# A change to a kernel

A Trainium2 kernel in raw Bass. Each change is traced through the code before it is run; then its result is given, and at the end why.

## The inputs

From the reference program:

~~~python
D_MODEL = 2048
BATCH = 1
SEQ = 256
DEPTH = 2
CHUNK = 64
N_MIXERS = 3
N_RWKV = (DEPTH + 2) // N_MIXERS
N_RET = (DEPTH + 1) // N_MIXERS
N_MLSTM = DEPTH // N_MIXERS
NORM_EPS = 1e-6
RW_HEAD = 64
RW_HEADS = D_MODEL // RW_HEAD
RW_DECAY_LORA = max(32, int(round(1.8 * D_MODEL ** 0.5 / 32)) * 32)
RW_AAA_LORA = max(32, int(round(1.8 * D_MODEL ** 0.5 / 32)) * 32)
RW_MV_LORA = max(32, int(round(1.3 * D_MODEL ** 0.5 / 32)) * 32)
RW_GATE_LORA = max(32, int(round(0.6 * D_MODEL ** 0.8 / 32)) * 32)
RW_GN_EPS = 64e-5
RET_HEADS = 8
RET_DK = D_MODEL // RET_HEADS
RET_DV = 2 * D_MODEL // RET_HEADS
ROPE_BASE = 10000.0
ML_HEADS = 4
ML_DQK = D_MODEL // 2 // ML_HEADS
ML_DV = D_MODEL // ML_HEADS
ML_GATE_CAP = 15.0
D_FF = -(-8 * D_MODEL // (3 * 256)) * 256
kernel_name = 'hybrid_rwkv7_retention_mlstm_trunk'
F32 = jnp.float32
~~~

The reference program's inputs, by name, type and shape:

~~~text
x: float32 [1, 256, 2048]
positions: int32 [1, 256]
norm_mix: float32 [2, 2048]
norm_ffn: float32 [2, 2048]
norm_final: float32 [2048]
rw_mu: float32 [1, 6, 2048]
rw_w_rkv: float32 [1, 3, 2048, 2048]
rw_w0: float32 [1, 2048]
rw_w1: float32 [1, 2048, 96]
rw_w2: float32 [1, 96, 2048]
rw_a0: float32 [1, 2048]
rw_a1: float32 [1, 2048, 96]
rw_a2: float32 [1, 96, 2048]
rw_g1: float32 [1, 2048, 256]
rw_g2: float32 [1, 256, 2048]
rw_k_k: float32 [1, 2048]
rw_k_a: float32 [1, 2048]
rw_r_k: float32 [1, 32, 64]
rw_ln_w: float32 [1, 2048]
rw_ln_b: float32 [1, 2048]
rw_w_o: float32 [1, 2048, 2048]
rw_v0: float32 [1, 2048]
rw_v1: float32 [1, 2048, 64]
rw_v2: float32 [1, 64, 2048]
ret_w_in: float32 [1, 2048, 12288]
ret_gn_w: float32 [1, 4096]
ret_w_out: float32 [1, 4096, 2048]
ml_w_in: float32 [0, 2048, 6152]
ml_b_if: float32 [0, 8]
ml_hn_w: float32 [0, 2048]
ml_w_out: float32 [0, 2048, 2048]
ffn_w1: float32 [2, 2048, 5632]
ffn_w3: float32 [2, 2048, 5632]
ffn_w2: float32 [2, 5632, 2048]
~~~

## The kernel

This version passes the check below. Parts that the changes do not touch are left out, as marked.

~~~python
from contextlib import ExitStack
import numpy as np
import concourse.bass as bass
from concourse import mybir
ALU = mybir.AluOpType
ACT = mybir.ActivationFunctionType
AX_X = mybir.AxisListType.X
F32 = mybir.dt.float32
F32R = mybir.dt.float32r
I32 = mybir.dt.int32
P = 128
T = 256
D = 2048
DT = D // P
F = 5632
FT = F // P
CHUNK = 64
NC = T // CHUNK
LORA = 96
GLORA = 256
RET_HEADS = 8
RET_DK = D // RET_HEADS
RET_DV = 2 * D // RET_HEADS
# ... lines 24 to 27 left out
PAIRS = D // P
UNIT = 2048
# ... lines 30 to 47 left out
def shape_table():
# ... lines 49 to 53 left out
    half, s = p // 64, p % 64
# ... lines 55 to 57 left out
    put("head_ones", half[:, None] == half[None, :])
    put("ident2", s[:, None] == tt[None, :])
    pair = half[:, None] == np.arange(2)[None, :]
# ... lines 61 to 71 left out
def trunk_program(nc, x, positions, norm_mix, norm_ffn, norm_final, rw_mu, rw_w_rkv, rw_w0, rw_w1, rw_w2,
                  rw_a0, rw_a1, rw_a2, rw_g1, rw_g2, rw_k_k, rw_k_a, rw_r_k, rw_ln_w, rw_ln_b, rw_w_o,
                  ret_w_in, ret_gn_w, ret_w_out, ffn_w1, ffn_w3, ffn_w2, table, out):
    units = {}
    total = 0
    for name, n in (("decay", 2), ("rate", 2), ("key", 16), ("rec", 16), ("val", 16), ("gate", 4), ("rw_out", DT),
                    ("up0", 8 * UP_BLOCKS), ("down0", FT), ("ret", 12 * RET_HEADS), ("ret_out", 2 * DT),
                    ("up1", 8 * UP_BLOCKS), ("down1", FT)):
        units[name] = total
        total += n
    w1s = [ffn_w1[l].rearrange("(kt p) n -> p kt n", p=P) for l in range(2)]
    w3s = [ffn_w3[l].rearrange("(kt p) n -> p kt n", p=P) for l in range(2)]
    w2s = [ffn_w2[l].rearrange("(kt p) n -> p kt n", p=P) for l in range(2)]
    ret_in = ret_w_in[0].rearrange("(kt p) n -> p kt n", p=P)
    ret_out = ret_w_out[0].rearrange("(kt p) n -> p kt n", p=P)
# ... lines 87 to 89 left out
    KB = 1024
    def place(name, shape, offset, dtype=F32):
        return nc.alloc_sbuf_tensor_at(name, shape, dtype, offset=base + offset)
    x_res = place("x_res", [P, DT, T], 0)
    raw = place("raw", [P, 2, UNIT], 16 * KB)
    w_hi = place("w_hi", [P, 2, UNIT], 32 * KB, F32R)
    w_lo = place("w_lo", [P, 2, UNIT], 48 * KB, F32R)
# ... lines 97 to 113 left out
    x_rows = place("x_rows", [P, 2, D], zone)
    param_rows = place("param_rows", [P, PARAM_BLOCKS, P], zone + 16 * KB)
    out_rows = place("out_rows", [P, 2, D], zone)
# ... lines 117 to 136 left out
    solve_t = place("solve_t", [P, 1024], quad_at + 32 * KB)
    val_t = place("val_t", [P, 4, T], quad_at + 36 * KB)
    rk_t = place("rk_t", [P, 4, T], quad_at + 40 * KB)
    bonus = place("bonus", [P, DT, T], quad_at + 32 * KB)
    inv_at = quad_at + 64 * KB
    assert base + inv_at + 16 * KB <= nc.sbuf_usable_end
    prep_t = place("prep_t", [P, 4, T], inv_at)
    prep_x = place("prep_x", [P, 2, 4, T], inv_at + 4 * KB)
    b_wide = place("b_wide", [P, 2, NC, 2, 64], inv_at + 4 * KB)
    tri_rows = place("tri_rows", [P, 8, NC, 64], inv_at + 8 * KB)
    tri = place("tri", [P, 64, 64], inv_at)
    inv_t = place("inv_t", [P, PAIRS * NC, 64], inv_at)
    lora_hi = place("lora_hi", [P, 1, T], inv_at + 12 * KB, F32R)
    lora_lo = place("lora_lo", [P, 1, T], inv_at + 13 * KB, F32R)
    lora_mid = place("lora_mid", [P, 1, T], inv_at + 14 * KB)
    glora_hi = place("glora_hi", [P, 2, T], 96 * KB, F32R)
    glora_lo = place("glora_lo", [P, 2, T], 98 * KB, F32R)
    chunk_decay = place("chunk_decay", [P, PAIRS, NC], rvar_at)
    prep_inv = place("prep_inv", [P, 4, T], inv_at + 12 * KB)
    v_feat = place("v_feat", [P, DT, T], 64 * KB)
    y_all = place("y_all", [P, PAIRS, NC, 64], 80 * KB)
    scan_at = 32 * KB
    quad_wide = place("quad_wide", [P, 8, 4, 2, 64], scan_at)
    v_wide = place("v_wide", [P, 4, 2, 64], scan_at + 16 * KB)
    inv_wide = place("inv_wide", [P, 8, 2, 64], scan_at + 18 * KB)
    kbv_rows = place("kbv_rows", [P, 4, 2 * P + 64], scan_at + 22 * KB)
    state = place("state", [P, PAIRS, 64], scan_at + 27 * KB)
    mix_wide = place("mix_wide", [P, 4, 3, 2, 64], 96 * KB)
    x_stack = place("x_stack", [P, 2, 64], 102 * KB)
    u_stack = place("u_stack", [P, 2, 64], 102 * KB + 512)
    state_dec = place("state_dec", [P, 4, 64], 103 * KB)
    y_wide = place("y_wide", [P, 4, NC, 2, 64], inv_at)
    y_mean = place("y_mean", [P, 64], inv_at + 8 * KB)
    y_inv = place("y_inv", [P, 64], inv_at + 9 * KB)
    y_scale = place("y_scale", [P, 64, 2], inv_at + 10 * KB)
    att = place("att", [P, DT, T], 64 * KB)
    def const(name):
        c, n = TABLE_COLS[name]
        return tab[:, c:c + n]
    def param(name, tile):
        r, _ = PARAM_ROWS[name]
        return prm[:, r + tile:r + tile + 1]
    ident, ones = const("ident"), const("ones")
    with ExitStack() as ctx:
# ... lines 181 to 187 stand in the diff
        tables_in = sem("tables_in")
        rows_in = sem("rows_in")
        params_t = sem("params_t")
        params_ready = sem("params_ready")
        k_rest_ready = sem("k_rest_ready")
        x_turned = sem("x_turned")
        x_ready = sem("x_ready")
        norm_sq = sem("norm_sq")
        norm_stat = sem("norm_stat")
        norm_var = sem("norm_var")
        norm_eps_added = sem("norm_eps_added")
        norm_rstd = sem("norm_rstd")
        hn_ready = sem("hn_ready")
        hn_hi = sem("hn_hi")
        hn_lo = sem("hn_lo")
        up_free = sem("up_free")
        silu_done = sem("silu_done")
        hid_hi_done = sem("hid_hi_done")
        hid_lo_done = sem("hid_lo_done")
        out_turned = sem("out_turned")
        out_ready = sem("out_ready")
        out_stored = sem("out_stored")
        pos_in = sem("pos_in")
        decay_in = sem("decay_in")
        rope_step = sem("rope_step")
        rope_sin = sem("rope_sin")
        rope_ready = sem("rope_ready")
        rot_mul = sem("rot_mul")
        rot_done = sem("rot_done")
        v_evac = sem("v_evac")
        silu_g_done = sem("silu_g_done")
        scores_done = sem("scores_done")
        probs_done = sem("probs_done")
        y_done = sem("y_done")
        y_evac = sem("y_evac")
        mean_done = sem("mean_done")
        centred = sem("centred")
        y_sq = sem("y_sq")
        var_done = sem("var_done")
        y_eps_added = sem("y_eps_added")
        y_var = sem("y_var")
        y_rstd = sem("y_rstd")
        y_scaled = sem("y_scaled")
        gated = sem("gated")
# ... lines 232 to 253 stand in the diff
            for k in range(rows):
                a_hi, a_lo = xs(k)
                for f in range(-(-cols // P)):
                    c = slice(f * P, min((f + 1) * P, cols))
                    for m, (w, a) in enumerate(((hi, a_hi), (hi, a_lo), (lo, a_hi))):
                        mm = nc.tensor.matmul(tile_out(f), w[:, k, c], a,
                                              start=(first and k == 0 and m == 0 and f % 2 == 0),
                                              stop=(last and k == rows - 1 and m == 2), skip_group_check=True)
            mm.then_inc(unit_used, 1)
        def x_tiles(k0, pe=None, fill=None):
            def xs(k):
                if pe is not None and (k0 + k) % 4 == 0:
                    pe.wait_ge(hn_lo, 4 * fill + (k0 + k) // 4 + 1)
                return x_hi[:, k0 + k, :], x_lo[:, k0 + k, :]
            return xs
        def bank_tile(b, f):
            if isinstance(b, int):
                return acc[:, b + f // 2, T * (f % 2):T * (f % 2) + T]
            return acc[:, bass.ds(b + f // 2, 1), T * (f % 2):T * (f % 2) + T].rearrange("p a t -> p (a t)")
        def norm_bank(q):
            return 3 if q == norm_of["up1"] else 7
        def norm_act(act, q, early=None):
            for j in range(4):
                act.wait_ge(x_ready, 4 * q + j + 1)
                if j >= 2:
                    act.wait_ge(norm_stat, 4 * q + j - 1)
                nc.scalar.activation(work[:, j % 2], x_res[:, 4 * j:4 * j + 4], ACT.Square).then_inc(norm_sq, 1)
            if early is not None:
                early(0)
                early(1)
            act.wait_ge(norm_var, q + 1)
            nc.scalar.activation(rstd[:], rvar[:], ACT.Sqrt).then_inc(norm_rstd, 1)
        def norm_pe(pe, q):
            for j in range(4):
                pe.wait_ge(norm_sq, 4 * q + j + 1)
                for k in range(4):
                    mm = nc.tensor.matmul(acc[:, norm_bank(q), 0:T], ones, work[:, j % 2, k], start=(j == 0 and k == 0),
                                          stop=(j == 3 and k == 3))
                mm.then_inc(norm_stat, 1)
        def norm_dve(dve, q, early=None):
            if early is not None:
                early(0)
                early(1)
            dve.wait_ge(norm_stat, 4 * q + 4)
            nc.vector.tensor_scalar(rvar[:], acc[:, norm_bank(q), 0:T], 1.0 / D, NORM_EPS, ALU.mult,
# ... lines 299 to 308 left out
        def fill_act(act, i, before_group=None, after_group=None):
            for j in range(4):
# ... lines 311 to 313 left out
                nc.scalar.activation(x_hi[:, 4 * j:4 * j + 4], work[:, j % 2], ACT.Copy).then_inc(hn_hi, 1)
                if after_group is not None:
                    after_group(j)
        def fill_dve(dve, i, group, after_group=None):
            def low(j):
                dve.wait_ge(hn_hi, 4 * i + j + 1)
                nc.vector.tensor_tensor(x_lo[:, 4 * j:4 * j + 4], work[:, j % 2],
                                        x_hi[:, 4 * j:4 * j + 4].bitcast(F32), ALU.subtract).then_inc(hn_lo, 1)
# ... lines 322 to 331 left out
        def up_sp(sp, l):
            n0 = units[f"up{l}"]
            with sp.Fori(0, UP_BLOCKS) as i:
                for u in range(8):
                    w = (w1s, w3s)[u // 4][l]
                    load_unit(sp, n0 + u, w[:, 4 * (u % 4):4 * (u % 4) + 4, bass.ds(i * 512, 512)], (4, 512), off=8 * i)
        def up_act(act, l):
            n0 = units[f"up{l}"]
# ... lines 340 to 353 left out
            def silu(i):
                act.wait_ge(unit_used, 8 * i + n0 + 8)
                nc.scalar.activation(work[:, 0].rearrange("p a t -> p (a t)").rearrange("p (b s) -> p b s", b=2),
                                     acc[:, bass.ds((i % 2) * 4, 2), :], ACT.Silu).then_inc(silu_done, 1)
            def hidden_hi(i):
                act.wait_ge(up_free, UP_BLOCKS * l + 2 + i)
                nc.scalar.activation(hid_hi[:, bass.ds(4 * i, 4), :], work[:, 1], ACT.Copy).then_inc(hid_hi_done, 1)
# ... lines 361 to 363 left out
            split_hi(act, units[f"down{l}"])
            silu(UP_BLOCKS - 1)
            split_hi(act, units[f"down{l}"] + 1)
            hidden_hi(UP_BLOCKS - 1)
        def up_dve(dve, l):
            n0 = units[f"up{l}"]
# ... lines 370 to 380 left out
            def glu(i):
                dve.wait_ge(silu_done, UP_BLOCKS * l + 1 + i)
                dve.wait_ge(hid_lo_done, UP_BLOCKS * l + i)
                nc.vector.tensor_tensor(work[:, 1].rearrange("p a t -> p (a t)").rearrange("p (b s) -> p b s", b=2),
                                        acc[:, bass.ds((i % 2) * 4 + 2, 2), :],
                                        work[:, 0].rearrange("p a t -> p (a t)").rearrange("p (b s) -> p b s", b=2),
                                        ALU.mult).then_inc(up_free, 1)
            def hidden_lo(i):
                dve.wait_ge(hid_hi_done, UP_BLOCKS * l + 1 + i)
                nc.vector.tensor_tensor(hid_lo[:, bass.ds(4 * i, 4), :], work[:, 1],
                                        hid_hi[:, bass.ds(4 * i, 4), :].bitcast(F32),
                                        ALU.subtract).then_inc(hid_lo_done, 1)
# ... lines 393 to 395 left out
            split_lo(dve, units[f"down{l}"])
            glu(UP_BLOCKS - 1)
            split_lo(dve, units[f"down{l}"] + 1)
            hidden_lo(UP_BLOCKS - 1)
        def up_pe(pe, l, fill):
            n0 = units[f"up{l}"]
# ... lines 402 to 408 left out
        def out_sp(sp, stage, w, kt):
            for b in range(2):
                n0 = units[stage] + b * kt // 2
                with sp.Fori(0, kt // 4) as j:
                    for u in range(2):
                        load_unit(sp, n0 + u, w[:, bass.ds(4 * j + 2 * u, 2), 1024 * b:1024 * b + 1024], (2, 1024),
                                  off=2 * j)
        def out_act(act, stage, kt, early):
            for b in range(2):
                n0 = units[stage] + b * kt // 2
                with act.Fori(early if b == 0 else 0, kt // 4) as j:
                    for u in range(2):
                        split_hi(act, n0 + u, off=2 * j)
        def out_dve(dve, stage, kt, early, banks=(4, 0)):
            n0 = units[stage]
            def add(b):
                for g in range(2):
                    dve.wait_ge(unit_used, n0 + (b + 1) * kt // 2)
# ... lines 427 to 430 left out
            with dve.Fori(early, kt // 4) as j:
                for u in range(2):
                    split_lo(dve, n0 + u, off=2 * j)
            n1 = n0 + kt // 2
# ... lines 435 to 437 left out
            with dve.Fori(1, kt // 4) as j:
# ... lines 439 to 441 left out
        def out_pe(pe, stage, hi, lo, kt, before_block, before_last, banks=(4, 0), after_pair=()):
            for b in range(2):
                n0 = units[stage] + b * kt // 2
                bank = banks[b]
                def pair(j, first, last):
                    for u in range(2):
                        def xs(k):
                            if isinstance(j, int):
                                return hi[:, 4 * j + 2 * u + k, :], lo[:, 4 * j + 2 * u + k, :]
                            at = bass.ds(4 * j + 2 * u + k, 1)
# ... lines 452 to 463 left out
                with pe.Fori(done, kt // 4 - 1) as j:
# ... lines 465 to 467 left out
                pair(kt // 4 - 1, False, True)
        def down_pe(pe, l):
# ... lines 470 to 473 left out
            out_pe(pe, f"down{l}", hid_hi, hid_lo, FT, before_block,
# ... lines 475 to 478 left out
        for _ in range(3):
            e = 2.0 ** (7 - int(np.floor(np.log2(rest))))
            parts_2pi.append(float(np.floor(rest * e) / e))
            rest -= parts_2pi[-1]
        parts_2pi.append(float(np.float32(rest)))
        def rope_dve(dve):
            step = 0
            def then(ins):
                nonlocal step
                step += 1
                ins.then_inc(rope_step, 1)
                dve.wait_ge(rope_step, step)
            ang, turns, half = rot_b[:, 0], rot_b[:, 1], rot_c[:, 0]
            dve.wait_ge(pos_in, 16)
            then(nc.vector.tensor_copy(ang, pos_i[:]))
            then(nc.vector.tensor_scalar(ang, ang, const("inv_freq"), None, ALU.mult))
            then(nc.vector.tensor_scalar(turns, ang, 1.0 / TWO_PI, 1.5 * 2.0 ** 23, ALU.mult, ALU.add))
            then(nc.vector.tensor_scalar(turns, turns, 1.5 * 2.0 ** 23, None, ALU.subtract))
            for c in parts_2pi:
                then(nc.vector.scalar_tensor_tensor(out=ang, in0=turns, scalar=-c, in1=ang, op0=ALU.mult, op1=ALU.add))
            pi_below = 3.1415925
            then(nc.vector.tensor_scalar(ang, ang, pi_below, -pi_below, ALU.min, ALU.max))
            dve.wait_ge(rope_sin, 2)
            then(nc.vector.tensor_tensor(half, half, half, ALU.mult))
            nc.vector.tensor_scalar(cos[:], half, -2.0, 1.0, ALU.mult, ALU.add).then_inc(rope_ready, 1)
        rope_steps = 5 + len(parts_2pi)
        def rope_act(act):
            act.wait_ge(x_ready, 4 * (norm_of["ret"] + 1))
            act.dma_start(pos_i[:], positions.to_broadcast([P, T])).then_inc(pos_in, 16)
            c, n = TABLE_COLS["ret_decay"]
            act.dma_start(ret_decay[:], table[:, c:c + n].rearrange("p (h t) -> p h t", h=RET_HEADS)).then_inc(decay_in, 16)
            act.wait_ge(rope_step, rope_steps)
            nc.scalar.activation(sin[:], rot_b[:, 0], ACT.Sin).then_inc(rope_sin, 1)
            nc.scalar.activation(rot_c[:, 0], rot_b[:, 0], ACT.Sin, scale=0.5).then_inc(rope_sin, 1)
        n_ret = units["ret"]
        def ret_sp(sp):
            with sp.Fori(0, RET_HEADS) as h:
                off = 12 * h
                for u in range(4):
                    src = ret_in[:, 8 * (u % 2):8 * (u % 2) + 8, bass.ds(D * (u // 2) + RET_DK * h, RET_DK)]
                    load_unit(sp, n_ret + u, src, (8, RET_DK), off=off)
                for u in range(8):
                    src = ret_in[:, 4 * (u % 4):4 * (u % 4) + 4, bass.ds(2 * D * (1 + u // 4) + RET_DV * h, RET_DV)]
                    load_unit(sp, n_ret + 4 + u, src, (4, RET_DV), off=off)
# ... lines 523 to 529 stand in the diff
                    for tt in range(2):
                        c = slice(P * tt, P * tt + P)
                        for m, (a, w) in enumerate(((x_hi, hi), (x_lo, hi), (x_hi, lo))):
                            mm = nc.tensor.matmul(acc[:, 2 + tt, :], a[:, 4 * u + k, c], w[:, k, :],
                                                  start=(u == 0 and k == 0 and m == 0),
                                                  stop=(u == 3 and k == 3 and m == 2), skip_group_check=True)
                mm.then_inc(unit_used, 1)
            def outputs(h):
                pe.wait_ge(probs_done, 1 + h)
                pe.wait_ge(v_evac, 1 + h)
                pe.wait_ge(y_var, h)
                for f in range(4):
                    c = slice(P * f, P * f + P)
                    nc.tensor.matmul(bank_tile(6, f), v_rows[:, 0, c], probs[:, 0:T], start=(f % 2 == 0), stop=False,
                                     skip_group_check=True)
                    mm = nc.tensor.matmul(bank_tile(6, f)[:, P:T], v_rows[:, 1, c], probs[:, T:T + P], start=False,
                                          stop=True, skip_group_check=True)
                mm.then_inc(y_done, 1)
            def head_sum(h, ready, src, col, done):
                pe.wait_ge(ready, 1 + h)
                for f in range(4):
                    mm = nc.tensor.matmul(acc[:, 6, col:col + T], ones, src[:, f], start=(f == 0), stop=(f == 3),
                                          skip_group_check=True)
                mm.then_inc(done, 1)
            def scores(h):
                pe.wait_ge(rot_done, 1 + h)
                for jt in range(2):
                    for d in range(2):
                        mm = nc.tensor.matmul(acc[:, 7, T * jt:T + P * jt], qk_rot[:, 1, d, P * jt:P * jt + P],
                                              qk_rot[:, 0, d, P * jt:T], start=(jt == 0 and d == 0), stop=(d == 1),
                                              skip_group_check=True)
                mm.then_inc(scores_done, 1)
            def head(h, behind):
                off = 12 * h
                if behind:
                    pe.wait_ge(rot_done, h)
                for u in range(4):
                    xs = x_tiles(8 * (u % 2)) if behind else x_tiles(8 * (u % 2), pe, fill)
                    unit_product(pe, n_ret + u, (8, RET_DK), xs, lambda f: bank_tile(u // 2, f),
                                 u % 2 == 0, u % 2 == 1, off=off)
                if behind:
                    outputs(h - 1)
                values_unit(0, off)
                values_unit(1, off)
# ... lines 574 to 594 left out
        def ret_act(act):
# ... lines 596 to 599 left out
            def take_y(h):
                act.wait_ge(y_done, 1 + h)
                act.wait_ge(gated, h)
                nc.scalar.activation(two_banks(y_head[:]), acc[:, 6:8], ACT.Copy).then_inc(y_evac, 1)
# ... lines 604 to 609 left out
            def take_v(h):
                act.wait_ge(unit_used, n_ret + 8 + 12 * h)
                act.wait_ge(y_done, h)
                nc.scalar.activation(v_rows[:], acc[:, 2:4], ACT.Copy).then_inc(v_evac, 1)
            def high(h):
                act.wait_ge(gated, 1 + h)
                nc.scalar.activation(ret_hi[:, bass.ds(4 * h, 4), :], work[:, 1], ACT.Copy).then_inc(ret_hi_done, 1)
# ... lines 617 to 645 left out
            n_out = units["ret_out"]
# ... lines 647 to 657 left out
        def ret_dve(dve):
            def rotate(h, behind):
# ... lines 660 to 672 left out
                nc.vector.tensor_tensor(qk_rot[:, :, 0, :], rot_a, rot_b, ALU.subtract)
                nc.vector.tensor_tensor(qk_rot[:, :, 1, :], rot_c, rot_d, ALU.add).then_inc(rot_done, 1)
            def decay_scores(h):
                dve.wait_ge(scores_done, 1 + h)
                dve.wait_ge(y_done, h)
                d = ret_decay[:, bass.ds(h, 1), :].rearrange("p a t -> p (a t)")
# ... lines 679 to 694 left out
            def gate(h):
                dve.wait_ge(y_rstd, 1 + h)
                r0, _ = PARAM_ROWS["ret_gn_w"]
                for f in range(4):
                    gain = prm[:, r0 + 4 * h + f:r0 + 4 * h + f + 1] if isinstance(h, int) else prm[:, bass.ds(4 * h + (r0 + f), 1)]
# ... lines 700 to 706 left out
            def low(h):
                dve.wait_ge(ret_hi_done, 1 + h)
                nc.vector.tensor_tensor(ret_lo[:, bass.ds(4 * h, 4), :], work[:, 1],
                                        ret_hi[:, bass.ds(4 * h, 4), :].bitcast(F32), ALU.subtract).then_inc(ret_lo_done, 1)
# ... lines 711 to 736 left out
            n_out = units["ret_out"]
# ... lines 738 to 747 left out
        SLOT_K, SLOT_B, SLOT_A, SLOT_R = range(4)
        DECAY_SCALE = float(np.exp(-0.5))
        GROUPS = PAIRS * NC
        n_dec, n_rate, n_gate = (units[k] for k in ("decay", "rate", "gate"))
        MU = {"rec": 0, "decay": 1, "key": 2, "val": 3, "rate": 4, "gate": 5}
        BLOCKS_BEFORE = {"key": 0, "rec": 4, "val": 8}
        W_ROW = {"rec": 0, "key": 1, "val": 2}
# ... lines 755 to 788 left out
        v_loaded = sem("v_loaded")
        bonus_loaded = sem("bonus_loaded")
        wide_done = sem("wide_done")
        state_zero = sem("state_zero")
        m_mm = sem("m_mm")
        m_done = sem("m_done")
        kbv_done = sem("kbv_done")
        x_mm = sem("x_mm")
        x_done = sem("x_done")
        u_mm = sem("u_mm")
        u_done = sem("u_done")
        y_mm = sem("y_mm")
        y_taken = sem("y_taken")
        s_mm = sem("s_mm")
        dec_done = sem("dec_done")
        s_done = sem("s_done")
        ln_step = sem("ln_step")
        ln_centred = sem("ln_centred")
        ln_sq = sem("ln_sq")
        ln_var = sem("ln_var")
        ln_scale = sem("ln_scale")
        att_gain = sem("att_gain")
        att_bonus = sem("att_bonus")
        ln_root = sem("ln_root")
        y_wide_first = sem("y_wide_first")
        y_wide_done = sem("y_wide_done")
        yt_mm = sem("yt_mm")
        att_ready = sem("att_ready")
        att_hi_done = sem("att_hi_done")
        att_lo_done = sem("att_lo_done")
        tri_dram = nc.dram_tensor("tri_dram", (P, 64 * 64), F32, kind="Internal").ap()
        inv_dram = nc.dram_tensor("inv_dram", (P, 64 * 64), F32, kind="Internal").ap()
        a_dram = nc.dram_tensor("a_dram", (P, DT * T), F32, kind="Internal").ap()
        v_dram = nc.dram_tensor("v_dram", (P, DT, T), F32, kind="Internal").ap()
        bonus_dram = nc.dram_tensor("bonus_dram", (P, DT, T), F32, kind="Internal").ap()
        def stacked(dram, g0, n):
            return dram[2 * g0:2 * (g0 + n), :].rearrange("(g h) (s t) -> g (h s) t", h=2, s=64).rearrange("g r t -> r g t")
        def flat(ap):
            return ap.rearrange("p a t -> p (a t)")
        def param4(name, i, k):
            r, _ = PARAM_ROWS[name]
            if isinstance(i, int):
                return prm[:, r + 4 * i + k:r + 4 * i + k + 1]
            return prm[:, bass.ds(4 * i + (r + k), 1)]
        def lora_sp(sp, n, down, up):
            k = down.shape[1]
            load_unit(sp, n, down.rearrange("(kt p) n -> p kt n", p=P), (DT, k))
            load_unit(sp, n + 1, up.rearrange("p (a n) -> p a n", a=1), (1, D), parts=k)
        def rwkv_sp(sp):
            lora_sp(sp, n_dec, rw_w1[0], rw_w2[0])
            lora_sp(sp, n_rate, rw_a1[0], rw_a2[0])
            for name in ("key", "rec", "val"):
                w = rw_w_rkv[0, W_ROW[name]].rearrange("(kt p) n -> p kt n", p=P)
                with sp.Fori(0, 4) as i:
                    for u in range(4):
                        load_unit(sp, units[name] + u, w[:, 4 * u:4 * u + 4, bass.ds(i * 512, 512)], (4, 512), off=4 * i)
            g1 = rw_g1[0].rearrange("(kt p) n -> p kt n", p=P)
            g2 = rw_g2[0].rearrange("(kt p) n -> p kt n", p=P)
            for u in range(2):
                load_unit(sp, n_gate + u, g1[:, 8 * u:8 * u + 8, :], (8, GLORA))
            for u in range(2):
                load_unit(sp, n_gate + 2 + u, g2[:, u:u + 1, :], (1, D))
            out_sp(sp, "rw_out", rw_w_o[0].rearrange("(kt p) n -> p kt n", p=P), DT)
        POOL_DIFFS = ("rate", "key")
        def diff_pool(pool):
            pool.wait_ge(h_ready, 4)
            for n in range(4, 4 + 4 * len(POOL_DIFFS)):
                j = n % 4
                pool.wait_ge(hn_lo, n - 1)
                nc.gpsimd.tensor_tensor(work[:, j % 2], h_in[:, 4 * j:4 * j + 4, 0:T], h_in[:, 4 * j:4 * j + 4, 1:T + 1],
                                        ALU.subtract).then_inc(mix_diff, 1)
        def mixed_dve(dve, name):
            i, mu = fill_of[name], MU[name]
            def group(j):
                if i == 0:
                    for k in range(4 * j, 4 * j + 4):
                        last = nc.vector.scalar_tensor_tensor(out=h_in[:, k, 1:T + 1], in0=x_res[:, k],
                                                              scalar=param("norm_mix", k), in1=rstd[:], op0=ALU.mult,
                                                              op1=ALU.mult)
                    last.then_inc(h_ready, 1)
                    dve.wait_ge(h_ready, j + 1)
                if name not in POOL_DIFFS:
                    nc.vector.tensor_tensor(work[:, j % 2], h_in[:, 4 * j:4 * j + 4, 0:T],
                                            h_in[:, 4 * j:4 * j + 4, 1:T + 1], ALU.subtract).then_inc(mix_diff, 1)
                dve.wait_ge(mix_diff, 4 * i + j + 1)
                for k in range(4):
                    last = nc.vector.scalar_tensor_tensor(out=work[:, j % 2, k], in0=work[:, j % 2, k],
                                                          scalar=param("rw_mu", DT * mu + 4 * j + k),
                                                          in1=h_in[:, 4 * j + k, 1:T + 1], op0=ALU.mult, op1=ALU.add)
                return last
            def after_group(j):
                if j == 1 and name == "rec":
                    prep_dve(dve, 2, 1)
                if j == 2 and name in BLOCKS_BEFORE or j == 2 and name == "gate":
                    split_lo(dve, units[name])
            fill_dve(dve, i, group, after_group)
            if name in BLOCKS_BEFORE or name == "gate":
                split_lo(dve, units[name] + 1)
        def take_block(act, name, i, dst, done):
            act.wait_ge(unit_used, units[name] + 4 + 4 * i)
            nc.scalar.activation(two_banks(dst), block_banks(i), ACT.Copy).then_inc(done, 1)
        def mixed_act(act, name):
            def before_group(j):
                act.wait_ge(unit_used, units[name] - 3 + j)
            def after_group(j):
                if j == 1:
                    split_hi(act, units[name])
                if j == 2 and name == "rec":
                    take_block(act, "key", 3, quad[:, SLOT_K, 12:16, :], block_free)
                if j == 3:
                    split_hi(act, units[name] + 1)
            fill_act(act, fill_of[name], before_group, after_group)
        def lora_pe(pe, name, n, which):
# ... lines 902 to 907 left out
            unit_product(pe, n + 1, (1, D), lambda k: (lora_hi[0:LORA, 0, :], lora_lo[0:LORA, 0, :]),
                         lambda f: bank_tile(0, f), True, True, parts=LORA)
        def lora_split_act(act, dst, src, which):
            act.wait_ge(lora_act, which + 1)
            nc.scalar.activation(dst, src, ACT.Copy).then_inc(lora_hi_done, 1)
        def lora_mid_act(act, n, which, func):
            act.wait_ge(unit_used, n + 1)
            src = lora_mid[0:LORA]
            nc.scalar.activation(flat(src), acc[0:LORA, 0, 0:T], func).then_inc(lora_act, 1)
            lora_split_act(act, lora_hi[0:LORA], src, which)
        def sigmoids(act, n, bias_name, slot, j):
            act.wait_ge(unit_used, n + 2)
            for kt in range(4 * j, 4 * j + 4):
                ins = nc.scalar.activation(quad[:, slot, kt, :], bank_tile(0, kt), ACT.Sigmoid, bias=param(bias_name, kt))
            ins.then_inc(sig_done, 1)
        def lora_split_dve(dve, lo, hi, src, which):
            dve.wait_ge(lora_hi_done, which + 1)
            nc.vector.tensor_tensor(lo, src, hi.bitcast(F32), ALU.subtract).then_inc(lora_lo_done, 1)
        def block_pe(pe, name, i, after=None, inside=None):
            pe.wait_ge(block_free, BLOCKS_BEFORE[name] + i)
            for u in range(4):
                pe.wait_ge(hn_lo, 4 * fill_of[name] + u + 1)
                bank = (i % 2) * 2
                unit_product(pe, units[name] + u, (4, 512), x_tiles(4 * u), lambda f: bank_tile(bank, f), u == 0,
# ... lines 932 to 934 left out
        def block_banks(i):
            return acc[:, bass.ds((i % 2) * 2, 2), :]
        def prep_act(act, i, part):
            tiles = bass.ds(4 * i, 4)
# ... lines 939 to 962 left out
        def prep_dve(dve, i, part):
            tiles = bass.ds(4 * i, 4)
# ... lines 965 to 975 left out
        def prep_pool(pool):
# ... lines 977 to 979 left out
            for i in range(4):
                tiles = slice(4 * i, 4 * i + 4)
# ... lines 982 to 987 left out
                nc.gpsimd.tensor_tensor(a_t, p_t, a_t, ALU.subtract).then_inc(cum_gap, 1)
# ... lines 989 to 1009 left out
        def tri_pool(pool):
# ... lines 1011 to 1014 left out
            for p in range(PAIRS):
                if p >= 2:
                    pool.wait_ge(tri_mm, p - 1)
                src = quad[:, SLOT_B, p, :].rearrange("p (c a t) -> p c a t", c=NC, a=1).to_broadcast([P, NC, 2, 64])
                nc.gpsimd.tensor_tensor(b_wide[:, p % 2], src, mask, ALU.mult).then_inc(b_wide_done, 1)
        def tri_act(act):
            for q in range(PAIRS // 4):
                act.wait_ge(tri_masked, 4 * q + 4)
                rows = tri_rows[:, 4 * (q % 2):4 * (q % 2) + 4].rearrange("p a c t -> p (a c) t")
                act.dma_start(stacked(tri_dram, 4 * NC * q, 4 * NC), rows).then_inc(tri_stored[q % 2], 16)
# ... lines 1025 to 1070 left out
        def part(ap3, pair, t0, n=CHUNK):
            if isinstance(pair, int):
                return ap3[:, pair, t0:t0 + n]
            return flat(ap3[:, bass.ds(pair, 1), bass.ds(t0, n)])
# ... lines 1075 to 1082 left out
        def scan_pool(pool):
# ... lines 1084 to 1087 left out
            def step(g, k, least):
# ... lines 1089 to 1091 left out
                slot = k if not isinstance(g, int) else (g + k) % 8
# ... lines 1093 to 1096 left out
                if isinstance(pair, int):
                    src = quad[:, :, pair, t0:t0 + CHUNK].rearrange("p q (a t) -> p q a t", a=1)
                    v_src, i_src = v_feat[:, pair, t0:t0 + CHUNK], inv_t[:, pair * NC + t0 // CHUNK, :]
                else:
                    src = quad[:, :, bass.ds(pair, 1), bass.ds(t0, CHUNK)]
                    v_src = part(v_feat, pair, t0)
                    i_src = flat(inv_t[:, bass.ds(pair * NC + (g + k) // PAIRS, 1), :])
                nc.gpsimd.tensor_tensor(quad_wide[:, slot], src.to_broadcast([P, 4, 2, 64]), four, ALU.mult)
                nc.gpsimd.tensor_tensor(v_wide[:, slot % 4], v_src.rearrange("p (a t) -> p a t", a=1).to_broadcast([P, 2, 64]),
                                        one, ALU.mult)
                nc.gpsimd.tensor_tensor(inv_wide[:, slot], i_src.rearrange("p (a t) -> p a t", a=1).to_broadcast([P, 2, 64]),
# ... lines 1108 to 1118 left out
        def scan_pe(pe):
# ... lines 1120 to 1122 left out
            def step(g, k, least):
                (k0, s0, on0), (k1, s1, on1), (k2, s2, on2), (k3, s3, on3) = scan_parts(g, k, least)
                if on0:
# ... lines 1126 to 1133 left out
                    else:
                        ar = quad[:, SLOT_A:SLOT_R + 1, bass.ds(pair, 1), bass.ds(t0, CHUNK)].rearrange("p q a t -> p q (a t)")
# ... lines 1136 to 1179 left out
        def part_state(pair):
            return state[:, pair, :] if isinstance(pair, int) else flat(state[:, bass.ds(pair, 1), :])
        def scan_act(act):
            def step(g, k, least):
                (k0, s0, on0), (k1, s1, on1), (k2, s2, on2), (k3, s3, on3) = scan_parts(g, k, least)
                if on0:
# ... lines 1186 to 1188 left out
                    nc.scalar.activation(kbv_rows[:, s0 % 4], acc[:, 2 + s0 % 2, 0:2 * P + 64], ACT.Copy).then_inc(kbv_done, 1)
                if on2:
                    pair, t0 = at(g, k2)
                    act.wait_ge(u_mm, g + k2 + 1)
                    nc.scalar.activation(u_stack[:, s2 % 2], acc[:, 5, 0:64], ACT.Copy).then_inc(u_done, 1)
                    if isinstance(pair, int):
                        dec = chunk_decay[:, pair, t0 // CHUNK:t0 // CHUNK + 1]
                    else:
                        dec = flat(chunk_decay[:, bass.ds(pair, 1), bass.ds((g + k2) // PAIRS, 1)])
                    nc.scalar.activation(state_dec[:, s2 % 4], part_state(pair), ACT.Copy, scale=dec).then_inc(dec_done, 1)
                if on3:
# ... lines 1200 to 1203 left out
                    else:
                        o = y_all[:, bass.ds(pair, 1), bass.ds((g + k3) // PAIRS, 1), :].rearrange("p a b t -> p (a b t)")
                    nc.scalar.activation(o, acc[:, 6, 0:64], ACT.Copy).then_inc(y_taken, 1)
            act.wait_ge(state_zero, 1)
            turns(act, step)
        def scan_dve(dve):
            masks = const("chunk_mask").rearrange("p (q h t) -> p q h t", q=2, h=2)
            def step(g, k, least):
# ... lines 1212 to 1223 left out
                if on3:
# ... lines 1225 to 1229 left out
                    else:
                        dec = flat(chunk_decay[:, bass.ds(pair, 1), bass.ds((g + k3) // PAIRS, 1)])
# ... lines 1232 to 1234 left out
        def y_groups(j):
            return y_all[:, 4 * j:4 * j + 4].rearrange("p a c v -> p (a c) v"), slice(16 * j, 16 * j + 16)
        def y_out(engine, p):
            src = y_all[:, p].rearrange("p c (a v) -> p c a v", a=1).to_broadcast([P, NC, 2, 64])
            factor = y_scale[:, NC * p:NC * p + NC].rearrange("p c (h a) -> p c h a", a=1)
            return engine.tensor_tensor(y_wide[:, p % 4], src, factor.to_broadcast([P, NC, 2, 64]), ALU.mult)
        def finish_dve(dve):
# ... lines 1242 to 1249 left out
            def centre(j):
# ... lines 1251 to 1254 left out
                nc.vector.tensor_tensor(y, y, mean, ALU.subtract).then_inc(ln_centred, 1)
# ... lines 1256 to 1281 left out
            def low(j):
                dve.wait_ge(att_hi_done, j + 1)
                nc.vector.tensor_tensor(att_lo[:, 4 * j:4 * j + 4], att[:, 4 * j:4 * j + 4],
                                        att_hi[:, 4 * j:4 * j + 4].bitcast(F32), ALU.subtract).then_inc(att_lo_done, 1)
# ... lines 1286 to 1290 left out
        def finish_pool(pool):
# ... lines 1292 to 1297 left out
            def gate(j):
                pool.wait_ge(att_gain, j + 1)
                t = slice(4 * j, 4 * j + 4)
# ... lines 1301 to 1310 left out
        def finish_act(act):
# ... lines 1312 to 1324 left out
            for j in range(4):
                act.wait_ge(att_ready, j + 1)
                nc.scalar.activation(att_hi[:, 4 * j:4 * j + 4], att[:, 4 * j:4 * j + 4], ACT.Copy).then_inc(att_hi_done, 1)
# ... lines 1328 to 1347 left out
        def rwkv_pe(pe):
# ... lines 1349 to 1352 left out
            block_pe(pe, "key", 0)
            pe.wait_ge(sig_done, 8)
            with pe.Fori(1, 4) as i:
                block_pe(pe, "key", i, 1, lambda: prep_pe(pe, i - 1))
# ... lines 1357 to 1372 left out
            for u in range(2):
                unit_product(pe, n_gate + 2 + u, (1, D), lambda k: (glora_hi[:, u, :], glora_lo[:, u, :]),
# ... lines 1375 to 1387 left out
        def rwkv_act(act):
            act.sem_inc(block_free, 1)
            def early(u):
                if u == 0:
                    split_hi(act, n_dec, width=DT * LORA)
                else:
                    split_hi(act, n_dec + 1, parts=LORA)
# ... lines 1395 to 1403 left out
            split_hi(act, n_rate, width=DT * LORA)
            split_hi(act, n_rate + 1, parts=LORA)
            lora_mid_act(act, n_rate, 1, ACT.Copy)
            def after_key(j):
                if j == 1:
                    split_hi(act, units["key"])
            fill_act(act, fill_of["key"], lambda j: act.wait_ge(unit_used, n_rate + 1), after_key)
            sigmoids(act, n_rate, "rw_a0", SLOT_B, 0)
            split_hi(act, units["key"] + 1)
            for j in range(1, 4):
                sigmoids(act, n_rate, "rw_a0", SLOT_B, j)
            def block(name, i, prep=None, take=False):
                n0 = units[name]
# ... lines 1417 to 1419 left out
                if take:
                    take_block(act, "key", i - 1, quad[:, SLOT_K, bass.ds(4 * i - 4, 4), :], block_free)
# ... lines 1422 to 1428 left out
            block("key", 0)
            with act.Fori(1, 4) as i:
                block("key", i, i - 1, True)
# ... lines 1432 to 1437 left out
            def take_values(i):
                act.wait_ge(unit_used, units["val"] + 4 + 4 * i)
                act.wait_ge(val_stored, 16 * i)
                act.wait_ge(bonus_done, i)
                nc.scalar.activation(two_banks(val_t[:]), block_banks(i), ACT.Copy).then_inc(val_out, 1)
                act.wait_ge(val_out, 1 + i)
                act.sem_inc(block_free, 1)
                act.dma_start(v_dram[:, bass.ds(4 * i, 4), :], val_t[:]).then_inc(val_stored, 16)
            def store_bonus(i):
                act.wait_ge(bonus_done, 1 + i)
                act.dma_start(bonus_dram[:, bass.ds(4 * i, 4), :], rk_t[:]).then_inc(bonus_stored, 16)
            def val_block(i, behind):
                n0 = units["val"]
# ... lines 1451 to 1475 left out
            nc.scalar.activation(out_gate[:, 0:8].rearrange("p a t -> p (a t)").rearrange("p (b s) -> p b s", b=4),
                                 acc[:, 0:4], ACT.Copy).then_inc(gate_out, 1)
# ... lines 1478 to 1480 left out
            split_hi(act, units["rw_out"])
            split_hi(act, units["rw_out"] + 1)
            finish_act(act)
            out_act(act, "rw_out", DT, 1)
        def rwkv_dve(dve):
# ... lines 1486 to 1488 left out
            def early(u):
                if u == 0:
                    split_lo(dve, n_dec, width=DT * LORA)
                else:
                    split_lo(dve, n_dec + 1, parts=LORA)
# ... lines 1494 to 1498 left out
            split_lo(dve, n_rate, width=DT * LORA)
            split_lo(dve, n_rate + 1, parts=LORA)
            lora_split_dve(dve, lora_lo[0:LORA], lora_hi[0:LORA], lora_mid[0:LORA], 1)
            mixed_dve(dve, "key")
            dve.wait_ge(sig_done, 4)
            for kt in range(DT):
                last = nc.vector.tensor_tensor_scan(quad[:, SLOT_R, kt], const("scan_mask"), quad[:, SLOT_A, kt], 0.0,
                                                    ALU.mult, ALU.add)
            last.then_inc(cum_done, 1)
            def block(name, i, prep=None, take=False):
                n0 = units[name]
# ... lines 1510 to 1518 left out
            def receptance(i):
                dve.wait_ge(unit_used, units["rec"] + 4 + 4 * i)
                r = quad[:, SLOT_R, bass.ds(4 * i, 4), :]
                nc.vector.tensor_tensor(two_banks(r), block_banks(i), two_banks(r), ALU.mult).then_inc(block_free, 1)
            block("key", 0)
            with dve.Fori(1, 3) as i:
                block("key", i, i - 1)
                prep_dve(dve, i - 1, 1)
            block("key", 3, 2)
# ... lines 1528 to 1536 left out
            def rk(i):
                dve.wait_ge(block_free, 8)
                dve.wait_ge(bonus_stored, 16 * i)
                for k in range(4):
                    t = bass.ds(4 * i + k, 1)
# ... lines 1542 to 1550 left out
            def val_block(i, behind):
                n0 = units["val"]
# ... lines 1553 to 1576 left out
            split_lo(dve, units["rw_out"])
            split_lo(dve, units["rw_out"] + 1)
# ... lines 1579 to 1582 left out
        fills = ["decay", "rate", "key", "rec", "val", "gate", "up0", "ret", "up1"]
        fill_of = {name: i for i, name in enumerate(fills)}
        def normed_act(act, name):
            norm_act(act, norm_of[name], lambda u: split_hi(act, units[name] + u))
            fill_act(act, fill_of[name])
        def normed_dve(dve, name, gain, gain_tile):
            norm_dve(dve, norm_of[name], lambda u: split_lo(dve, units[name] + u))
            fill_dve(dve, fill_of[name], lambda j: norm_group(j, gain, gain_tile))
        param_pieces = []
        for name, src in (("norm_mix", norm_mix), ("norm_ffn", norm_ffn), ("norm_final", norm_final),
# ... lines 1593 to 1596 left out
            merge = {1: None, 2: "a b -> (a b)", 3: "a b c -> (a b c)"}[len(src.shape)]
            rows = (src.rearrange(merge) if merge else src).rearrange("(r c) -> r c", c=P)
            done = 0
            while done < n:
                first, blk = (r + done) % P, (r + done) // P
                k = min(n - done, P - first)
                param_pieces.append((param_rows[first:first + k, blk, :], rows[done:done + k, :]))
# ... lines 1604 to 1608 left out
        def _(sp):
            sp.dma_start(x_rows[:], x_dram).then_inc(rows_in, 16)
            sp.dma_start(tab[:], table[:, 0:tab_cols]).then_inc(tables_in, 16)
            for dst, src in param_pieces:
                sp.dma_start(dst, src).then_inc(tables_in, 16)
            rwkv_sp(sp)
            for l in range(2):
                up_sp(sp, l)
                out_sp(sp, f"down{l}", w2s[l], FT)
                if l == 0:
                    ret_sp(sp)
                    out_sp(sp, "ret_out", ret_out, 2 * DT)
            for j in range(4):
                sp.wait_ge(out_ready, j + 1)
                sp.dma_start(out_dram[:, :, 512 * j:512 * j + 512],
                             out_rows[:, :, 512 * j:512 * j + 512]).then_inc(out_stored, 16)
            sp.wait_ge(out_stored, 64)
# ... lines 1626 to 1629 left out
        def _(act):
            rwkv_act(act)
            for l in range(2):
                normed_act(act, f"up{l}")
                up_act(act, l)
                out_act(act, f"down{l}", FT, 1)
# ... lines 1636 to 1641 left out
            for j in range(4):
                act.wait_ge(out_turned, j + 1)
                nc.scalar.activation(out_rows[:, :, 512 * j:512 * j + 512], acc[:, 2 * (j % 2):2 * (j % 2) + 2],
                                     ACT.Copy).then_inc(out_ready, 1)
        @block.vector
        def _(dve):
# ... lines 1648 to 1661 left out
            for l in range(2):
                normed_dve(dve, f"up{l}", "norm_ffn", DT * l)
                up_dve(dve, l)
                out_dve(dve, f"down{l}", FT, 1)
# ... lines 1666 to 1676 left out
        def _(pe):
# ... lines 1678 to 1692 left out
            for l in range(2):
                norm_pe(pe, norm_of[f"up{l}"])
                up_pe(pe, l, fill_of[f"up{l}"])
# ... lines 1696 to 1722 left out
def kernel(**inputs):
# ... lines 1724 to 1727 left out
    for name in _INS:
        a = np.ascontiguousarray(inputs[name])
        arrays[f"in_{name}"] = a
        args.append(nc.dram_tensor(f"in_{name}", a.shape, mybir.dt.from_np(a.dtype), kind="ExternalInput").ap())
    arrays["shape_table"] = shape_table()
    args.append(nc.dram_tensor("shape_table", (P, TABLE_WIDTH), F32, kind="ExternalInput").ap())
    args.append(nc.dram_tensor("out_0", (1, T, D), F32, kind="ExternalOutput").ap())
# ... lines 1735 to 1737 left out
~~~

## The check

Each version is built for the chip and then run in the instruction-level simulator with its race detector on. The run must end, and the outputs must be finite and agree with the reference within bounds. A version can fail by a data race, a semaphore race, a deadlock, NaN or inf, wrong values, a read of memory that it has not written, or a refusal by the build. The simulator fills memory that was never written with NaN and refuses most reads of bytes that still belong to an earlier tile.

## Change 1, to the kernel above

~~~diff
--- before.py
+++ after.py
@@ -181,7 +181,7 @@
         def sem(name):
             return ctx.enter_context(nc.semaphore(name))
         acc = ctx.enter_context(nc.psum_tensor("acc", [P, 8, 512], F32))
-        w_loaded = [sem("w_loaded0"), sem("w_loaded1")]
+        w_loaded = [[sem(f"w_loaded{slot}{half}") for half in range(2)] for slot in range(2)]
         hi_done = sem("hi_done")
         lo_done = sem("lo_done")
         unit_used = sem("unit_used")
@@ -232,22 +232,31 @@
         ret_hi_done = sem("ret_hi_done")
         ret_lo_done = sem("ret_lo_done")
         def load_unit(sp, n, src, shape, off=0, parts=P):
-            if n >= 2:
-                sp.wait_ge(lo_done, n - 1 + off)
-            dst = raw[0:parts, n % 2, 0:shape[0] * shape[1]].rearrange("p (k n) -> p k n", k=shape[0])
-            sp.dma_start(dst, src).then_inc(w_loaded[n % 2], 16)
+            rows, cols = shape
+            for half in range(2):
+                if rows > 1:
+                    r, c = slice(half * rows // 2, (half + 1) * rows // 2), slice(0, cols)
+                else:
+                    r, c = slice(0, 1), slice(half * cols // 2, (half + 1) * cols // 2)
+                if n >= 2:
+                    sp.wait_ge(lo_done, 2 * (n - 2) + half + 1 + 2 * off)
+                dst = raw[0:parts, n % 2, 0:rows * cols].rearrange("p (k n) -> p k n", k=rows)
+                sp.dma_start(dst[:, r, c], src[:, r, c]).then_inc(w_loaded[n % 2][half], 16)
         def split_hi(act, n, off=0, parts=P, width=UNIT):
-            act.wait_ge(w_loaded[n % 2], 16 * (n // 2 + 1) + 8 * off)
             if n >= 2:
                 act.wait_ge(unit_used, n - 1 + off)
-            nc.scalar.activation(w_hi[0:parts, n % 2, 0:width], raw[0:parts, n % 2, 0:width],
-                                 ACT.Copy).then_inc(hi_done, 1)
+            for half in range(2):
+                act.wait_ge(w_loaded[n % 2][half], 16 * (n // 2 + 1) + 8 * off)
+                c = slice(half * width // 2, (half + 1) * width // 2)
+                nc.scalar.activation(w_hi[0:parts, n % 2, c], raw[0:parts, n % 2, c], ACT.Copy).then_inc(hi_done, 1)
         def split_lo(dve, n, off=0, parts=P, width=UNIT):
-            dve.wait_ge(hi_done, n + 1 + off)
-            nc.vector.tensor_tensor(w_lo[0:parts, n % 2, 0:width], raw[0:parts, n % 2, 0:width],
-                                    w_hi[0:parts, n % 2, 0:width].bitcast(F32), ALU.subtract).then_inc(lo_done, 1)
+            for half in range(2):
+                dve.wait_ge(hi_done, 2 * n + half + 1 + 2 * off)
+                c = slice(half * width // 2, (half + 1) * width // 2)
+                nc.vector.tensor_tensor(w_lo[0:parts, n % 2, c], raw[0:parts, n % 2, c],
+                                        w_hi[0:parts, n % 2, c].bitcast(F32), ALU.subtract).then_inc(lo_done, 1)
         def unit_product(pe, n, shape, xs, tile_out, first, last, off=0, parts=P):
-            pe.wait_ge(lo_done, n + 1 + off)
+            pe.wait_ge(lo_done, 2 * (n + 1) + 2 * off)
             rows, cols = shape
             hi = w_hi[0:parts, n % 2, 0:rows * cols].rearrange("p (k n) -> p k n", k=rows)
             lo = w_lo[0:parts, n % 2, 0:rows * cols].rearrange("p (k n) -> p k n", k=rows)
@@ -523,7 +532,7 @@
         def ret_pe(pe, fill):
             def values_unit(u, off):
                 n = n_ret + 4 + u
-                pe.wait_ge(lo_done, n + 1 + off)
+                pe.wait_ge(lo_done, 2 * (n + 1) + 2 * off)
                 hi = w_hi[:, n % 2, :].rearrange("p (k n) -> p k n", k=4)
                 lo = w_lo[:, n % 2, :].rearrange("p (k n) -> p k n", k=4)
                 for k in range(4):
~~~

### Trace

1. Hunks in order.
 - `w_loaded` becomes a 2x2 list of semaphores, indexed by slot and half, replacing two.
 - `load_unit` issues two DMAs per unit into `raw[:, n % 2]`, each with its own `lo_done` wait and its own `w_loaded[n % 2][half]`.
 - `split_hi` becomes two ACT copies per unit over column halves of `raw` and `w_hi`, with two `hi_done` increments.
 - `split_lo` becomes two DVE subtracts per unit into `w_lo`, with two `lo_done` increments.
 - `unit_product` waits `2 * (n + 1) + 2 * off` on `lo_done`.
 - `values_unit` in `ret_pe` takes the same new `lo_done` value.

2. Counting on `w_loaded`. Each (slot, half) semaphore gets 16 per unit of that slot. ACT waits `16 * (n // 2 + 1) + 8 * off`. For n=0 that is 16, for n=2 it is 32, and for `up0` with `off=8*i` one trip adds 64, which is four units per slot. For `ret`, off 12 adds 96, six units per slot. For `out_sp`, off 2 adds 16, one unit per slot. Can two DMAs in flight share one semaphore? The load of (n, half) waits for the lo of (n-2, half), which follows hi and therefore the full arrival of the previous load of that half. The Trainium skill's DMA page says two in-flight DMAs on one semaphore can satisfy a wait early; this wait keeps only one in flight per semaphore.

3. Counting on `hi_done` and `lo_done`. After half h of unit n each has reached 2n+h+1. DVE waits `2 * n + half + 1 + 2 * off` on `hi_done`: unit 0 gives 1 and 2, unit 4 gives 9 and 10, and key trip i=3 (off 12) gives 33 and 34, where that unit is number 16 and 2*16+1 = 33. PE waits `2 * (n + 1)`: unit 4 gives 10, both halves. The last unit is number 463 (2+2+48+4+16+88+44+96+32+88+44 = 464 units), so `lo_done` ends at 928, well below the 3712 that each `w_loaded` semaphore reaches. The printed waits agree with the doubled counts.

4. Buffers `w_hi` and `w_lo`. Can an early half overwrite weights still in use by PE? `act.wait_ge(unit_used, n - 1 + off)` stands before the half loop, so both ACT halves follow the whole product of unit n-2. PE waited for both lo halves of that unit, so DVE's reads of the old `w_hi` are over too. DVE writes `w_lo` only after `hi_done` of the new half, which inherits this. Closed by that `unit_used` wait.

5. Shapes of the two DMAs. (4,512): r is 0:2 then 2:4, flat columns 0:1024 and 1024:2048. (8,256): four rows each, again 1024. (2,1024): one row each. (1,2048): columns 0:1024 and 1024:2048. (16,96), the LORA down projections: eight rows each, flat 0:768 and 768:1536. `split_hi` with `width=DT * LORA` = 1536 cuts at 768, so load and split agree within one unit. Source and destination slices have equal shapes. The added operands are SBUF halves for ACT and DVE, starting at partition 0 and 4-byte aligned; both are legal.

6. Do the halves agree between different units in one slot? The load of unit n waits only for the same half index of unit n-2:
 `sp.wait_ge(lo_done, 2 * (n - 2) + half + 1 + 2 * off)`.
 That is sound only if half 0 of both units covers the same columns. `units` gives decay = 0,1; rate = 2,3; key from 4. Slot 0 receives unit 0 (width 1536), unit 2 (width 1536), then unit 4 (width 2048). Slot 1 receives unit 1, unit 3, unit 5, all cut at 1024; the first two use 96 partitions, which does not matter.

7. Unit 2 after unit 0: both cut at 768, half 0 waits `lo_done >= 1`, half 1 waits `>= 2`. Each covers exactly the bytes released.

8. Unit 4 after unit 2, key trip i=0, off=0. Half 0 waits `lo_done >= 2*2+0+1 = 5`. Value 5 is the end of DVE's half 0 of unit 2, which read `raw[:, 0, 0:768]`. The DMA then writes rows 0:2 of (4,512), that is `raw[:, 0, 0:1024]`. Columns 768:1024 belong to half 1 of unit 2, which ACT reads as `raw[0:128, 0, 768:1536]` and DVE reads in its second subtract. That subtract raises `lo_done` to 6.

9. Is there another edge that orders them? On SP the preceding loads are unit 3, whose waits are `lo_done >= 3` and `>= 4`; both lie below 5. Only half 1 of unit 4 waits for 6, and it is issued after half 0. Does 5 imply ACT's second copy finished? DVE's half 0 waited `hi_done >= 5`; ACT's half 1 is `hi_done` 6, so it does not. ACT half 1 also waits `w_loaded[0][1] >= 32`, and SP's load of half 0 of unit 4 does not wait for that. Nothing on the DVE side holds SP back, since the increment to 5 is posted before the second subtract executes. Thus 256 columns on 128 partitions are written by a DMA with no order against an ACT read and a DVE read. The DMA starting latency makes damage to the values uncertain, but the accesses remain unordered.

10. Could the left-out lines close it? `rwkv_sp` is printed: two `lora_sp` calls, then the key `Fori` directly, with nothing between on SP; `load_unit` is printed whole. The edge is absent.

11. Remaining slot changes. Key to rec, val, gate, rw_out, up, down, ret: every unit is 2048 wide and cut at 1024, so no further mismatch. `w_hi` and `w_lo` across unit 2 to 4 are guarded by the full `unit_used` wait of step 4. The doubled waits are satisfiable: half 1 of a load needs only lo of the earlier unit, so no cycle appears.

12. Weighing. The semaphore arithmetic is consistent and no deadlock is seen. The one fault is the partial release of slot 0 where the 1536-wide rate unit is followed by the 2048-wide key unit. It is unordered on every schedule and is met early in the RWKV part, before any output can be compared. The forecast is a reported data race on `raw`.

Verdict before the run: it fails with a data race (chance of passing: 5 in 100).

### Result

The version failed with a data race.

~~~text
RaceCondition: Single-core race (core 0)
WRITE(raw_50) without proper synchronization with prior op READ(raw_50) which is DVE instruction #78, but this WRITE is only synchronized with DVE instructions through #77. The current op is SDMA packets on HWDGE queue of SP (qSPDynamicHW) engines 0,1,2,3,4,5,6,7,8,9,10,11,12,13,14,15 (#23 on engine 0).
Prior Instruction I-3899 : DVE TensorTensor wait:S[hi_done]>=6 out=[dt.float32r@w_lo_52_set+768:[[4096, 128], [1, 768]]] in=[dt.float32@raw_50_set+768:[[4096, 128], [1, 768]], dt.float32@w_hi_51_set+768:[[4096, 128], [1, 768]]] op=AluOpType.subtract  update:S[lo_done]++1
Current Instruction I-162 :  SP DMACopy out=[dt.float32@raw_50_set:[[4096, 128], [512, 2], [1, 512]], R64[SP_bcreg0_lo:SP_bcreg0_hi]] in=[dt.float32@in_rw_w_rkv_set:R[SP_tmp_160][[2048, 128], [262144, 2], [1, 512]], R64[SP_bcreg0_lo:SP_bcreg0_hi]] queue=qSPDynamicHW mode=Copy oob_is_err=True cce_op=AluOpType.bypass single_packet=False ant_dge_precooked=True  update:S[w_loaded00]+=16
~~~

## Trying a fix

Steps 8 and 9 found it: DVE instruction #78 is unit 2's second subtract, reading `raw_50` from column 768 after `hi_done` 6. SP's `I-162` is unit 4's half 0, ordered only through #77. One SP wait for `lo_done` 6 before the key loop supplies the edge.

~~~diff
--- before.py
+++ after.py
@@ -847,4 +847,5 @@
             lora_sp(sp, n_dec, rw_w1[0], rw_w2[0])
             lora_sp(sp, n_rate, rw_a1[0], rw_a2[0])
+            sp.wait_ge(lo_done, 2 * n_rate + 2)
             for name in ("key", "rec", "val"):
                 w = rw_w_rkv[0, W_ROW[name]].rearrange("(kt p) n -> p kt n", p=P)
~~~

With `n_rate` 2 the wait is for 6, after both subtracts of unit 2, and thus after both ACT copies they waited for. All later units cut at 1024, so the halves agree. Deadlock is unlikely: the original load of unit 4 also waited for all of unit 2, and that work needs no key weights. The remaining risk is a left-out line that still uses an old count, or a later race hidden by this one. Chance of passing: 90 in 100.

The patched version passed the check.

The patched version passed, so the added wait closes the reported race; it was not run on a chip. The patch cures the fault: both subtracts of unit 2, and so both ACT copies that they waited for, precede the first key load. It gives up only the overlap of unit 4's half 0 with the load, the copy and the subtract of unit 2's second half; other split loads keep theirs. The printed code shows no other pair of units with this fault.

## Why change 1 failed

Half 0 of unit n may overwrite `raw` after half 0 of unit n-2 only if unit n is cut no further along the row; the count that half 1 waits for takes in both halves of unit n-2. `DT * LORA` breaks this for the first key unit. Before the change, `n - 1 + off` waited for the whole earlier unit. On a chip values could be harmed: 5 does not even imply that unit 2's second load has landed, since no wait behind that count covers this load and, by the Trainium skill's DMA page, one queue alone does not order the writes of two DMAs.

The trace in hindsight. The forecast was right, by the real cause. Steps 8 and 9 decided it and hold. The message does not print the wait value 5, but the instruction that it names as the last one synchronized fits it. Step 6 states its condition too strictly: a later unit whose cut lies at or before the earlier unit's cut would be safe as well. Step 3's total uses 88 for `8 * UP_BLOCKS`, whose definition is left out; 5632 / 512 = 11 supports it. The failing run settles that no unprinted line orders the DVE read. It reports only that read; the ACT read of step 9 was not reported by itself, and the wait in the patched version orders it too. The trace did not name the two loads that both write 768:1024, half 1 of unit 2 and half 0 of unit 4.

To carry over. When a change splits a shared buffer's release into parts, compare the cut points of consecutive occupants of each slot, especially where a shorter occupant is followed by a full one.
